# A change to a kernel

A Trainium2 kernel in Tile for eight cores. Each change is traced through the code before it is run; then its result is given, and at the end why.

## The inputs

From the reference program:

~~~python
D_MODEL = 1024
BATCH = 1
SEQ = 2048
DEPTH = 1
CHUNK = 64
N_PREV_CHUNKS = 8
BAND = N_PREV_CHUNKS + 1
D_MIX = D_MODEL
HEAD_DIM = 64
ATTN_WIDTH = D_MIX // 2
N_ATTN_HEADS = ATTN_WIDTH // HEAD_DIM
CONV_WIDTH = D_MIX // 4
CONV_K = 3
POOL_WIDTH = D_MIX - ATTN_WIDTH - CONV_WIDTH
POOL_WINDOWS = (2, 4, 8, 16)
N_POOL_GROUPS = len(POOL_WINDOWS)
POOL_GROUP = POOL_WIDTH // N_POOL_GROUPS
REL_CLIP = 128
D_IN = 3 * ATTN_WIDTH + 3 * CONV_WIDTH + POOL_WIDTH
D_FF = 4 * D_MODEL
EPS = 1e-6
NEG_INF = -1e30
kernel_name = "hybrid_chunked_attn_conv_pool_trunk"
_drawn_inputs = setup_float32
def setup_float32(seed: int = 0) -> dict:
    key = jax.random.key(0)
    ks = jax.random.split(key, 13)
    f32 = jnp.float32
    L = DEPTH
    x = jax.random.normal(ks[0], (BATCH, SEQ, D_MODEL), f32)
    norm1_g = 1.0 + 0.05 * jax.random.normal(ks[1], (L, D_MODEL), f32)
    w_in = jax.random.normal(ks[2], (L, D_MODEL, D_IN), f32) * D_MODEL ** -0.5
    q_norm_g = 1.0 + 0.05 * jax.random.normal(ks[3], (L, HEAD_DIM), f32)
    k_norm_g = 1.0 + 0.05 * jax.random.normal(ks[4], (L, HEAD_DIM), f32)
    rel_bias = 0.1 * jax.random.normal(ks[5], (L, N_ATTN_HEADS, 2 * REL_CLIP + 1), f32)
    conv_w = jax.random.normal(ks[6], (L, CONV_K, CONV_WIDTH), f32) * CONV_K ** -0.5
    pool_w = jax.random.normal(ks[7], (L, N_POOL_GROUPS, POOL_GROUP, POOL_GROUP), f32) * POOL_GROUP ** -0.5
    pool_scale = 0.5 + 0.1 * jax.random.normal(ks[8], (L, POOL_WIDTH), f32)
    w_out = jax.random.normal(ks[9], (L, D_MIX, D_MODEL), f32) * D_MIX ** -0.5
    norm2_g = 1.0 + 0.05 * jax.random.normal(ks[10], (L, D_MODEL), f32)
    w_mlp1 = jax.random.normal(ks[11], (L, D_MODEL, D_FF), f32) * D_MODEL ** -0.5
    w_mlp2 = jax.random.normal(ks[12], (L, D_FF, D_MODEL), f32) * D_FF ** -0.5
    return {"x": x, "norm1_g": norm1_g, "w_in": w_in, "q_norm_g": q_norm_g,
            "k_norm_g": k_norm_g, "rel_bias": rel_bias, "conv_w": conv_w,
            "pool_w": pool_w, "pool_scale": pool_scale, "w_out": w_out,
            "norm2_g": norm2_g, "w_mlp1": w_mlp1, "w_mlp2": w_mlp2}
def setup_float32(seed=0):
    import zlib
    import numpy as np
    out = dict(_drawn_inputs(seed))
    spreads = {}
    factors = {'q_norm_g': 8.0, 'k_norm_g': 8.0, 'rel_bias': 8.0}
    for name, (base, spread) in spreads.items():
        noise = np.random.default_rng([zlib.crc32(name.encode()), seed]).standard_normal(out[name].shape)
        drawn = base * np.exp(spread * noise) if base else spread * noise
        out[name] = __import__('jax').numpy.asarray(drawn.astype(out[name].dtype))
    for name, factor in factors.items():
        out[name] = (out[name] * factor).astype(out[name].dtype)
    return out
def setup_inputs():
    return {k: jnp.asarray(v).astype(jnp.bfloat16) for k, v in setup_float32(0).items()}
~~~

## The kernel

This version passes the check below.

~~~python
from contextlib import ExitStack
import numpy as np
import concourse.bass as bass
import concourse.tile as tile
from concourse import mybir
from concourse.libnrt import (
    PhysicalAddress,
    get_dma_mask_from_physical,
    logical_to_physical_core_id,
)
from concourse.masks import make_identity
BF = mybir.dt.bfloat16
F32 = mybir.dt.float32
ACT = mybir.ActivationFunctionType
ALU = mybir.AluOpType
POOL = mybir.EngineType.Pool
NCORE = 8
S = 2048
D = 1024
T = S // NCORE
NH = 8
DFF = 4096
EPS = 1e-6
NEG = -1e30
GROUPS = [list(range(8))]
def input_shard_spec():
    return {"x": (None, ("core_a", "core_b", "hbm"), None)}
def core_table():
    tab = np.zeros((NCORE, 128, 36), np.float32)
    tab[:, :, 0:32] = 1.0
    for t in range(2):
        for half in range(2):
            w = (2, 4, 8, 16)[2 * t + half]
            for pos in range(16):
                tab[0, 64 * half : 64 * half + 64, t * 16 + pos] = w / min(pos + 1, w)
    for r in range(NCORE):
        for hb in range(4):
            tab[r, :, 32 + hb] = 0.0 if 2 * r + hb >= 4 else NEG
    return tab
def routes(arm):
    rank = arm.logical % NCORE
    base = arm.logical - rank
    def to(q):
        dst = logical_to_physical_core_id(base + q, arm.node_id_4, trn_type="TRN2")
        return PhysicalAddress.from_phys(dst), get_dma_mask_from_physical(arm.pa.phys, dst)
    def lanes(q):
        src = logical_to_physical_core_id(base + q, arm.node_id_4, trn_type="TRN2")
        return get_dma_mask_from_physical(src, arm.pa.phys).bit_count()
    return rank, to, lanes
def kernel(tc, ins, outs):
    nc = tc.nc
    V, A, G, PE, SP = nc.vector, nc.scalar, nc.gpsimd, nc.tensor, nc.sync
    x_d = ins["x"][0]
    w_in, w_out = ins["w_in"][0], ins["w_out"][0]
    w1, w2 = ins["w_mlp1"][0], ins["w_mlp2"][0]
    out_d = outs[0][0]
    table = nc.inline_tensor(core_table(), name="core_table")
    with ExitStack() as es:
        const = es.enter_context(tc.tile_pool(name="const", bufs=1))
        wp = es.enter_context(tc.tile_pool(name="wp", bufs=11))
        act = es.enter_context(tc.tile_pool(name="act", bufs=1))
        tmp = es.enter_context(tc.tile_pool(name="tmp", bufs=2))
        psum = es.enter_context(
            tc.tile_pool(name="psum", bufs=1, space=bass.MemoryType.PSUM)
        )
        dram = es.enter_context(
            tc.tile_pool(name="dram", bufs=1, space=bass.MemoryType.DRAM)
        )
        es.enter_context(
            tc.manual_schedule(
                engines={
                    mybir.EngineType.PE, mybir.EngineType.Activation,
                    mybir.EngineType.DVE, POOL,
                }
            )
        )
        def mm_tile():
            return psum.tile([128, 512], F32, tag="mm", bufs=2, name="mm")
        def s_tile():
            return psum.tile([128, 1024], F32, tag="S", bufs=2, name="sps")
        def pt_tile():
            return psum.tile([128, 8, 128], BF, tag="PT", bufs=2, name="ptp")
        xs = act.tile([128, 2, D], BF, name="xs")
        for t in range(2):
            SP.dma_start(out=xs[:, t, :], in_=x_d[t * 128 : (t + 1) * 128, :])
        loads = []
        def behind(dma, ins, why):
            tc.add_manual_dep(
                dma.ins, ins.ins.name,
                mybir.DependencyInfo(
                    mybir.DependencyClass.Sync, mybir.DependencyReason.DATA
                ),
                reason=why,
            )
        def load(dma):
            if len(loads) >= 3:
                behind(dma, loads[-3], "a short DMA queue for small transfers")
            loads.append(dma)
            return dma
        def win_chunk(w, c, name):
            t = wp.tile([128, 8, 256], BF, tag="w", name=name)
            return t, load(SP.dma_start(
                out=t[:],
                in_=w[:, c * 256 : (c + 1) * 256].rearrange("(k p) c -> p k c", p=128),
            ))
        def wide_chunk(w, c, kh, name):
            t = wp.tile([128, 4, 512], BF, tag="w", name=name)
            return t, load(SP.dma_start(
                out=t[:],
                in_=w[kh * 512 : (kh + 1) * 512, c * 512 : (c + 1) * 512].rearrange(
                    "(k p) c -> p k c", p=128
                ),
            ))
        cst = const.tile([32, 128], BF, name="cst")
        C_G1, C_G2, C_CW, C_PS = 0, 8, 16, 22
        V.memset(cst[:].bitcast(F32), 0.0)
        A.dma_start(
            out=cst[0:8, :], in_=ins["norm1_g"][0].rearrange("(k p) -> k p", p=128)
        )
        rb = const.tile([8, 257], BF, name="rb")
        A.dma_start(out=rb[:], in_=ins["rel_bias"][0])
        wide = {}
        for c in (1, 2, 0):
            for kh in range(2):
                wide[c, kh] = wide_chunk(w_in, c, kh, "win")[0]
        win = {}
        for c in (7, 8, 9, 6):
            win[c] = win_chunk(w_in, c, "win")[0]
        epst = const.tile([128, 2], F32, name="epst")
        V.memset(epst[:], EPS)
        warm = const.tile([128, 512], BF, name="warm")
        V.memset(warm[:].bitcast(F32), 0.0)
        A.activation(out=epst[:, 1:2], in_=epst[:, 0:1], func=ACT.Sqrt)
        ident = const.tile([128, 128], BF, name="ident")
        make_identity(nc, ident[:])
        for _ in range(6):
            ps = mm_tile()
            PE.matmul(ps[:], lhsT=warm[:, 0:128], rhs=warm[:], start=True, stop=True)
        rbc = const.tile([128, 8, 1], BF, name="rbc")
        G.dma_start(
            out=rbc[:],
            in_=ins["rel_bias"][0][:, 256:257].partition_broadcast(128),
        )
        gqk = const.tile([128, 2, 64], BF, name="gqk")
        for i, name in enumerate(("q_norm_g", "k_norm_g")):
            G.dma_start(out=gqk[:, i, :], in_=ins[name][0].partition_broadcast(128))
        rv = const.tile([8, 384], BF, name="rv")
        V.memset(rv[:, 383:384], 0.0)
        V.tensor_copy(out=rv[:, 0:127], in_=rb[:, 256:257].to_broadcast([8, 127]))
        V.tensor_copy(out=rv[:, 127:383], in_=rb[:, 256:0:-1])
        rvd = dram.tile([8, 384], BF, name="rvd")
        G.dma_start(out=rvd[:], in_=rv[:])
        pid = nc.gpsimd.partition_id()
        tab = const.tile([128, 36], F32, name="tab")
        G.dma_start(
            out=tab[:],
            in_=table[bass.ds(pid, 1), :, :].rearrange("o p c -> (o p) c"),
        )
        kvh = act.tile([128, 2, 2048], BF, name="kvh")
        uzh = act.tile([128, 36], F32, name="uzh")
        G.memset(kvh[:].bitcast(F32), 0.0)
        G.memset(uzh[:], 0.0)
        col1 = tc.collective(
            replica_groups=GROUPS, sems=2, alternate_barrier_sems=True,
            shared_outs=[kvh[:], uzh[:]],
        )
        c1 = col1.__enter__()
        G.dma_start(
            out=cst[8:16, :], in_=ins["norm2_g"][0].rearrange("(k p) -> k p", p=128)
        )
        G.dma_start(
            out=cst[16:22, :], in_=ins["conv_w"][0].rearrange("i (k p) -> (i k) p", p=128)
        )
        G.dma_start(
            out=cst[22:24, :], in_=ins["pool_scale"][0].rearrange("(k p) -> k p", p=128)
        )
        flip = const.tile([128, 128], BF, name="flip")
        G.memset(flip[:], 0.0)
        G.affine_select(
            out=flip[:], in_=flip[:], compare_op=ALU.not_equal, fill=1.0, base=-127,
            pattern=[[1, 128]], channel_multiplier=1,
        )
        cT = const.tile([128, 32], F32, name="cT")
        hT = act.tile([128, 8, T], BF, name="hT")
        ctp = mm_tile()
        PE.matmul(ctp[:, 0:8], lhsT=cst[0:8, :], rhs=ident[0:8, 0:8], start=True, stop=True)
        V.tensor_copy(out=cT[:, 0:8], in_=ctp[:, 0:8])
        ss = act.tile([128, 2], F32, name="ss")
        for t in range(2):
            junk = tmp.tile([128, D], BF, name="junk", bufs=1)
            A.activation(
                out=junk[:], in_=xs[:, t, :], func=ACT.Square, accum_out=ss[:, t : t + 1]
            )
            for kh in range(2):
                tp = pt_tile()
                for k in range(4):
                    kk = 4 * kh + k
                    PE.transpose(
                        tp[:, k, :], xs[:, t, kk * 128 : (kk + 1) * 128], ident[:]
                    )
                V.tensor_tensor(
                    out=hT[:, 4 * kh : 4 * kh + 4, t * 128 : (t + 1) * 128],
                    in0=tp[:, 0:4, :],
                    in1=cT[:, 4 * kh : 4 * kh + 4].unsqueeze(2).to_broadcast([128, 4, 128]),
                    op=ALU.mult,
                )
        rap = rvd[:]
        rev = const.tile([128, 8, 256], BF, name="rev")
        A.dma_start(
            out=rev[:],
            in_=bass.AP(rap.tensor, rap.offset, [[1, 128], [384, 8], [1, 256]]),
        )
        for _ in range(2):
            ps = mm_tile()
            PE.matmul(ps[:], lhsT=warm[:, 0:128], rhs=warm[:], start=True, stop=True)
        ms = act.tile([128, 2], F32, name="ms")
        V.tensor_scalar(
            out=ms[:], in0=ss[:], scalar1=1.0 / D, scalar2=EPS, op0=ALU.mult, op1=ALU.add
        )
        ems = act.tile([128, 2], F32, name="ems")
        V.tensor_scalar(out=ems[:], in0=ms[:], scalar1=EPS, scalar2=None, op0=ALU.mult)
        rp = act.tile([128, 2, 2], F32, name="rp")
        V.reciprocal(out=rp[:, 0, :], in_=ms[:])
        A.activation(out=rp[:, 1, :], in_=rp[:, 0, :], func=ACT.Sqrt)
        qz = act.tile([128, 2, 4, 256], BF, name="qz")
        V.memset(qz[0:64, 1].bitcast(F32), 0.0)
        V.memset(qz[64:128, 0].bitcast(F32), 0.0)
        ones32 = const.tile([128, 128], F32, name="ones32")
        V.memset(ones32[:], 1.0)
        bt = act.tile([128, 2, 8, 640], BF, tag="bt_ft", name="bt")
        iw = const.tile([128, 2], F32, name="iw")
        for t in range(2):
            for hf in range(2):
                V.memset(
                    iw[64 * hf : 64 * hf + 64, t : t + 1], 1.0 / (2, 4, 8, 16)[2 * t + hf]
                )
        dg = act.tile([128, 2, 256], F32, name="dg")
        for i in range(2):
            for t in range(2):
                G.tensor_tensor(
                    out=dg[:, i, t * 128 : (t + 1) * 128], in0=ident[:],
                    in1=rp[:, i, t : t + 1].to_broadcast([128, 128]), op=ALU.mult,
                )
        mk = const.tile([128, 2, 384], BF, name="mk")
        for t in range(2):
            G.tensor_copy(
                out=mk[:, t, :].rearrange("p (b j) -> p b j", b=3),
                in_=tab[:, 32 + t : 35 + t].unsqueeze(2).to_broadcast([128, 3, 128]),
            )
            G.memset(mk[64:128, t, 0:64], NEG)
        pw = const.tile([128, 2, 128], BF, name="pw")
        G.memset(pw[:].bitcast(F32), 0.0)
        for hf in range(2):
            lo = 64 * hf
            G.dma_start(
                out=pw[lo : lo + 64, :, lo : lo + 64],
                in_=ins["pool_w"][0].rearrange("(a b) c d -> b c a d", b=2)[hf],
            )
        def two(ap):
            return ap.rearrange("p (a t) -> p a t", a=2)
        def rows_proj(dst, t, c):
            for k in range(8):
                PE.matmul(
                    dst, lhsT=hT[:, k, t * 128 : (t + 1) * 128],
                    rhs=wide[c, k // 4][:, k % 4, :], start=(k == 0), stop=(k == 7),
                )
        def heads(ap):
            return ap.rearrange("p (h c) -> p h c", h=8)
        def head_norm(ps, t, gain):
            sq = tmp.tile([128, 512], F32, name="sq")
            A.activation(out=sq[:], in_=ps, func=ACT.Square)
            src = ps
            if gain is not None:
                gp = tmp.tile([128, 512], F32, name="gp")
                V.tensor_tensor(
                    out=heads(gp[:]), in0=heads(ps),
                    in1=gain[:].to_broadcast([128, 8, 64]), op=ALU.mult,
                )
                src = gp[:]
            hs = tmp.tile([128, 8], F32, name="hs")
            V.tensor_reduce(
                out=hs[:], in_=heads(sq[:]), axis=mybir.AxisListType.X, op=ALU.add
            )
            V.tensor_scalar(
                out=hs[:], in0=hs[:], scalar1=1.0 / 64, scalar2=ems[:, t : t + 1],
                op0=ALU.mult, op1=ALU.add,
            )
            hi = tmp.tile([128, 8], F32, name="hi")
            V.reciprocal(out=hi[:], in_=hs[:])
            hr = tmp.tile([128, 8, 1], F32, name="hr")
            A.activation(out=hr[:, :, 0], in_=hi[:], func=ACT.Sqrt)
            nm = tmp.tile([128, 512], BF, name="nm")
            V.tensor_tensor(
                out=heads(nm[:]), in0=heads(src), in1=hr[:].to_broadcast([128, 8, 64]),
                op=ALU.mult,
            )
            return nm
        def flip4(nm):
            tp = pt_tile()
            for e in range(4):
                PE.transpose(tp[:, e, :], nm[:, e * 128 : (e + 1) * 128], ident[:])
            return tp
        rbf = const.tile([128, 8], F32, name="rbf")
        def bias_far(h):
            A.activation(
                out=bt[:, 0, h, 0:384], in_=mk[:, 0, :], func=ACT.Identity,
                bias=rbf[:, h : h + 1],
            )
        kv = act.tile([128, 2048], BF, name="kv")
        kT = kv[:, 0:1024].rearrange("p (a t) -> p a t", a=4)
        vN = kv[:, 1024:2048].rearrange("p (a c) -> p a c", a=2)
        kn = []
        for t in range(2):
            ps = s_tile()
            rows_proj(ps[:, 0:512], t, 1)
            kn.append(head_norm(ps[:, 0:512], t, None))
        V.tensor_copy(out=rbf[:], in_=rbc[:, :, 0])
        kvd = []
        for t in range(2):
            ps = mm_tile()
            rows_proj(ps[:], t, 2)
            tp = flip4(kn[t])
            kvd.append(A.copy(out=kT[:, :, t * 128 : (t + 1) * 128], in_=tp[:, 0:4, :]))
            V.tensor_scalar(
                out=vN[:, t, :], in0=ps[:], scalar1=rp[:, 1, t : t + 1], scalar2=None,
                op0=ALU.mult,
            )
        kv_done = kvd[1]
        for arm in tc.SwitchCoreId([POOL], n=256):
            rank, to, lanes = routes(arm)
            for step in (1, 2):
                if rank + step < NCORE:
                    pa, mask = to(rank + step)
                    c1.remote_dma(
                        kvh[:, 2 - step, :], kv[:], remote_sem=c1.sems[0],
                        pid=pa.pnc, routing_id=pa.rid, dma_engine_mask=mask,
                    )
            if rank == NCORE - 1:
                c1.wait_entry_barrier(synchronizes=[kvh[:]])
            n = sum(lanes(rank - s) for s in (1, 2) if rank >= s)
            if n:
                c1.wait_inc(c1.sems[0], n, acquire=[kvh[:]])
        G.tensor_tensor(
            out=bt[:, 1, :, 0:384],
            in0=mk[:, 1:2, :].to_broadcast([128, 8, 384]),
            in1=rbc[:].to_broadcast([128, 8, 384]), op=ALU.add,
        )
        ctp = mm_tile()
        PE.matmul(
            ctp[:, 0:24], lhsT=cst[0:32, :], rhs=ident[0:32, 8:32], start=True, stop=True
        )
        V.tensor_copy(out=cT[:, 8:32], in_=ctp[:, 0:24])
        for i in range(4):
            ps = mm_tile()
            PE.matmul(
                ps[:], lhsT=flip[:],
                rhs=rev[:, 2 * i : 2 * i + 2, :].rearrange("p h j -> p (h j)"),
                start=True, stop=True,
            )
            A.copy(
                out=bt[:, 1, 2 * i : 2 * i + 2, 384:640],
                in_=ps[:].rearrange("p (h j) -> p h j", h=2),
            )
        gq = const.tile([128, 1, 64], F32, name="gq")
        V.scalar_tensor_tensor(
            out=gq[:, 0, :], in0=gqk[:, 0, :], scalar=0.125, in1=gqk[:, 1, :],
            op0=ALU.mult, op1=ALU.mult,
        )
        qn = []
        for t in range(2):
            ps = s_tile()
            rows_proj(ps[:, 0:512], t, 0)
            qn.append(head_norm(ps[:, 0:512], t, gq))
            bias_far(t)
        def q_T(t):
            tp = flip4(qn[t])
            for hf in range(2):
                lo, hi = 64 * hf, 64 * hf + 64
                A.copy(
                    out=qz[lo:hi, hf, :, t * 128 : (t + 1) * 128], in_=tp[lo:hi, 0:4, :]
                )
        msp = mm_tile()
        PE.matmul(
            msp[:], lhsT=ones32[:], rhs=dg[:].rearrange("p a t -> p (a t)"),
            start=True, stop=True,
        )
        Rb = act.tile([128, 2, 256], F32, name="Rb")
        A.copy(out=Rb[:].rearrange("p a t -> p (a t)"), in_=msp[:])
        mixT = act.tile([128, 8, T], BF, name="mixT")
        r2b = Rb[:, 0:1, :].to_broadcast([128, 2, 256])
        r1b = Rb[:, 1:2, :].to_broadcast([128, 2, 256])
        def proj_T(dst, c):
            for j in range(2):
                for k in range(8):
                    PE.matmul(
                        dst[:, j * 256 : (j + 1) * 256],
                        lhsT=win[c][:, k, j * 128 : (j + 1) * 128],
                        rhs=hT[:, k, :],
                        start=(k == 0), stop=(k == 7),
                    )
        gcs = act.tile([128, 512], F32, name="gcs")
        ps = mm_tile()
        proj_T(ps, 7)
        q_T(0)
        V.tensor_tensor(out=two(gcs[:]), in0=two(ps[:]), in1=r2b, op=ALU.mult)
        V.memset(bt[0:64, 1, :, 576:640], NEG)
        V.tensor_copy(out=bt[:, 0, :, 512:640], in_=bt[:, 1, :, 512:640])
        V.tensor_scalar(
            out=bt[:, 0, :, 384:512], in0=bt[:, 1, :, 384:512],
            scalar1=tab[:, 35:36], scalar2=None, op0=ALU.add,
        )
        zt = act.tile([128, 2, 2 + T], F32, name="zt")
        ps = mm_tile()
        proj_T(ps, 8)
        q_T(1)
        for h in range(2, 5):
            bias_far(h)
        V.tensor_tensor(
            out=zt[:, :, 2:], in0=two(ps[:]), in1=two(gcs[:]), op=ALU.mult
        )
        ut = act.tile([128, 2, 16 + T], F32, name="ut")
        ps = mm_tile()
        proj_T(ps, 9)
        for h in range(5, 8):
            bias_far(h)
        V.tensor_tensor(out=ut[:, :, 16:], in0=two(ps[:]), in1=r1b, op=ALU.mult)
        uzo = act.tile([128, 36], F32, name="uzo")
        V.tensor_copy(out=two(uzo[:, 0:32]), in_=ut[:, :, T : T + 16])
        V.tensor_copy(out=two(uzo[:, 32:36]), in_=zt[:, :, T : T + 2])
        conv_y = [act.tile([128, T], F32, name=f"cvy{j}") for j in range(2)]
        def conv(j, lo, hi):
            cw = lambda i: cT[:, C_CW + 2 * i + j : C_CW + 2 * i + j + 1]
            ya = tmp.tile([128, T], F32, name="cva")
            V.tensor_scalar(
                out=ya[:, lo:hi], in0=zt[:, j, lo:hi], scalar1=cw(0), scalar2=None,
                op0=ALU.mult,
            )
            for i, yb in ((1, tmp.tile([128, T], F32, name="cvb")), (2, conv_y[j])):
                V.scalar_tensor_tensor(
                    out=yb[:, lo:hi], in0=zt[:, j, lo + i : hi + i], scalar=cw(i),
                    in1=ya[:, lo:hi], op0=ALU.mult, op1=ALU.add,
                )
                ya = yb
        for j in range(2):
            conv(j, 2, T)
        for arm in tc.SwitchCoreId([POOL], n=256):
            rank, to, lanes = routes(arm)
            if rank + 1 < NCORE:
                pa, mask = to(rank + 1)
                c1.remote_dma(
                    uzh[:], uzo[:], remote_sem=c1.sems[1],
                    pid=pa.pnc, routing_id=pa.rid, dma_engine_mask=mask,
                )
            if rank >= 1:
                c1.wait_inc(c1.sems[1], lanes(rank - 1), acquire=[uzh[:]])
        col1.__exit__(None, None, None)
        gbs = act.tile([128, 512], F32, name="gbs")
        ps = mm_tile()
        proj_T(ps, 6)
        V.tensor_tensor(out=two(gbs[:]), in0=two(ps[:]), in1=r1b, op=ALU.mult)
        def after_kv(dma):
            behind(dma, kv_done, "weights behind the K and V exchange")
        for c in range(2):
            for kh in range(2):
                wide[3 + c, kh], d_ = wide_chunk(w_out, c, kh, "wo")
                after_kv(d_)
        w1c = []
        for c in range(16):
            t_, d_ = win_chunk(w1, c, "w1c")
            after_kv(d_)
            w1c.append(t_)
        w2c = {}
        for dh in range(2):
            for c in range(8):
                w2c[dh, c] = wide_chunk(w2, dh, c, "w2c")[0]
        def halo_in():
            G.tensor_copy(out=zt[:, :, 0:2], in_=two(uzh[:, 32:36]))
            G.tensor_copy(out=ut[:, :, 0:16], in_=two(uzh[:, 0:32]))
        def pool_sums(j):
            w0 = (2, 8)[j]
            cur, off = ut[:, j, :], 0
            s = 1
            while s < w0:
                nxt = tmp.tile([128, 16 + T], F32, name=f"pl{s}", bufs=1)
                G.tensor_tensor(
                    out=nxt[:, off + s :], in0=cur[:, off + s :],
                    in1=cur[:, off : 16 + T - s], op=ALU.add,
                )
                off += s
                s *= 2
                cur = nxt[:, :]
            big = tmp.tile([128, 16 + T], F32, name="plb")
            G.tensor_copy(out=big[0:64, 16:], in_=cur[0:64, 16:])
            G.tensor_tensor(
                out=big[64:128, 16:], in0=cur[64:128, 16:],
                in1=cur[64:128, 16 - s : 16 + T - s], op=ALU.add,
            )
            G.tensor_tensor(
                out=big[:, 16:32], in0=big[:, 16:32], in1=tab[:, j * 16 : j * 16 + 16],
                op=ALU.mult,
            )
            return big
        pl_m, pl_ps = {}, {}
        def pool_mean(j, big):
            mt = pl_m[j] = tmp.tile([128, T], BF, name="plm")
            V.scalar_tensor_tensor(
                out=mt[:], in0=big[:, 16:], scalar=iw[:, j : j + 1], in1=ut[:, j, 16:],
                op0=ALU.mult, op1=ALU.subtract,
            )
        def pool_mm(j):
            ps = pl_ps[j] = mm_tile()
            PE.matmul(ps[:, 0:T], lhsT=pw[:, j, :], rhs=pl_m[j][:], start=True, stop=True)
        def pool_out(j):
            A.mul(
                out=mixT[:, 6 + j, :], in_=pl_ps[j][:, 0:T],
                mul=cT[:, C_PS + j : C_PS + j + 1],
            )
        def conv_gate(j):
            G.tensor_tensor(
                out=mixT[:, 4 + j, :], in0=conv_y[j][:], in1=gbs[:, j * T : (j + 1) * T],
                op=ALU.mult,
            )
        x1 = act.tile([128, 2, D], F32, name="x1")
        h2T = act.tile([128, 8, T], BF, name="h2T")
        ss2 = act.tile([128, 2], F32, name="ss2")
        ops = {}
        def out_mm(t, c2, steps):
            if 0 in steps:
                ops[t, c2] = mm_tile()
            for i in steps:
                e = (4 + i) % 8
                PE.matmul(
                    ops[t, c2][:], lhsT=mixT[:, e, t * 128 : (t + 1) * 128],
                    rhs=wide[3 + c2, e // 4][:, e % 4, :], start=(i == 0), stop=(i == 7),
                )
        def out_res(t, c2):
            half = slice(c2 * 512, (c2 + 1) * 512)
            V.tensor_tensor(
                out=x1[:, t, half], in0=ops[t, c2][:], in1=xs[:, t, half], op=ALU.add
            )
            xb = tmp.tile([128, 512], BF, name="x1b")
            A.copy(out=xb[:], in_=x1[:, t, half])
            return xb
        def out_proj(t, c2):
            out_mm(t, c2, range(8))
            return out_res(t, c2)
        def to_h2T(t, c2, xb):
            tp = pt_tile()
            for k in range(4):
                PE.transpose(tp[:, k, :], xb[:, k * 128 : (k + 1) * 128], ident[:])
            g0 = C_G2 + 4 * c2
            V.tensor_tensor(
                out=h2T[:, 4 * c2 : 4 * c2 + 4, t * 128 : (t + 1) * 128], in0=tp[:, 0:4, :],
                in1=cT[:, g0 : g0 + 4].unsqueeze(2).to_broadcast([128, 4, 128]),
                op=ALU.mult,
            )
        def sumsq2(t):
            junk = tmp.tile([128, D], BF, name="junk", bufs=1)
            A.activation(
                out=junk[:], in_=x1[:, t, :], func=ACT.Square, accum_out=ss2[:, t : t + 1]
            )
        def k_slice(hp, b):
            if b < 4:
                off = hp * 256 + (b % 2) * 128
                return kvh[:, b // 2, off : off + 128]
            return kT[:, hp, (b - 4) * 128 : (b - 3) * 128]
        def v_slice(h, b):
            if b < 4:
                off = 1024 + (b % 2) * 512 + h * 64
                return kvh[:, b // 2, off : off + 64]
            return vN[:, b - 4, h * 64 : h * 64 + 64]
        units = [(t, h) for t in range(2) for h in range(NH)]
        NU = len(units)
        ssum = [tmp.tile([128, 8], F32, name=f"ssum{t}", bufs=1) for t in range(2)]
        sps, prs, tps, pTs, oacc, yas = {}, {}, {}, {}, {}, {}
        def scores(i):
            t, h = units[i]
            hp, hf = h // 2, h % 2
            sps[i] = s_tile()
            for b in (4, 3, 2, 1, 0):
                PE.matmul(
                    sps[i][:, b * 128 : (b + 1) * 128],
                    lhsT=qz[:, hf, hp, t * 128 : (t + 1) * 128],
                    rhs=k_slice(hp, t + b), start=True, stop=True,
                )
        sbs = {}
        def row_max(i):
            t, h = units[i]
            sb = tmp.tile([128, 640], F32, name="sb", bufs=2)
            nmx = tmp.tile([128, 1], F32, name="nmx", bufs=4)
            V.tensor_tensor_reduce(
                out=sb[:], in0=sps[i][:, 0:640], in1=bt[:, t, h, :], scale=-1.0,
                scalar=3.0e38, op0=ALU.add, op1=ALU.min, accum_out=nmx[:],
            )
            sbs[i] = sb, nmx
        def exps(i):
            t, h = units[i]
            sb, nmx = sbs[i]
            prs[i] = tmp.tile([128, 640], BF, name="pr", bufs=3)
            A.activation(
                out=prs[i][:], in_=sb[:], func=ACT.Exp, scale=-1.0, bias=nmx[:],
                accum_out=ssum[t][:, h : h + 1],
            )
        def transposes(i):
            tps[i] = pt_tile()
            for b in range(5):
                PE.transpose(
                    tps[i][:, b, :], prs[i][:, b * 128 : (b + 1) * 128], ident[:]
                )
        def copies(i):
            pTs[i] = tmp.tile([128, 5, 128], BF, name="pT", bufs=4)
            if i % 5 in (0, 2, 4):
                V.tensor_copy(out=pTs[i][:], in_=tps[i][:, 0:5, :])
            else:
                A.copy(out=pTs[i][:], in_=tps[i][:, 0:5, :])
        def pv(i):
            t, h = units[i]
            if h == 0:
                oacc[t] = mm_tile()
            for b in range(5):
                PE.matmul(
                    oacc[t][:, h * 64 : h * 64 + 64], lhsT=pTs[i][:, b, :],
                    rhs=v_slice(h, t + b), start=(b == 0), stop=(b == 4),
                )
        def y_scale(t):
            rs = tmp.tile([128, 8, 1], F32, name="rs")
            V.reciprocal(out=rs[:, :, 0], in_=ssum[t][:])
            yas[t] = tmp.tile([128, 512], BF, name="ya")
            V.tensor_tensor(
                out=heads(yas[t][:]), in0=heads(oacc[t][:]),
                in1=rs[:].to_broadcast([128, 8, 64]), op=ALU.mult,
            )
        def y_T(t):
            tp = flip4(yas[t])
            A.copy(out=mixT[:, 0:4, t * 128 : (t + 1) * 128], in_=tp[:, 0:4, :])
        halo_in()
        bigs = [pool_sums(j) for j in range(2)]
        xb = {}
        scores(0)
        scores(1)
        for i in range(NU + 3):
            if i < NU:
                row_max(i)
            if 2 <= i < NU + 2:
                copies(i - 2)
            if i < NU:
                exps(i)
            if 1 <= i <= NU:
                transposes(i - 1)
            if i + 2 < NU:
                scores(i + 2)
            if i >= 3:
                pv(i - 3)
            if i == 5:
                for j in range(2):
                    conv(j, 0, 2)
                for j in range(2):
                    conv_gate(j)
            if i in (6, 7):
                pool_mean(i - 6, bigs[i - 6])
            if i in (7, 8):
                pool_mm(i - 7)
            if i in (8, 9):
                pool_out(i - 8)
            if i == 10:
                y_scale(0)
            if i == 11:
                y_T(0)
            if 10 <= i < 14:
                out_mm(0, 0, [i - 10])
            if 14 <= i < 18:
                out_mm(0, 0, [i - 10])
        xb[0, 0] = out_res(0, 0)
        y_scale(1)
        xb[0, 1] = out_proj(0, 1)
        to_h2T(0, 0, xb[0, 0])
        y_T(1)
        xb[1, 0] = out_proj(1, 0)
        to_h2T(0, 1, xb[0, 1])
        xb[1, 1] = out_proj(1, 1)
        fT = act.tile([128, 32, T], BF, tag="bt_ft", name="fT")
        def m1(dst, c, t0, n):
            for j in range(2):
                for k in range(8):
                    PE.matmul(
                        dst[:, j * 256 + t0 : j * 256 + t0 + n],
                        lhsT=w1c[c][:, k, j * 128 : (j + 1) * 128],
                        rhs=h2T[:, k, t0 : t0 + n],
                        start=(k == 0), stop=(k == 7),
                    )
        def m1_out(src, c):
            rl = tmp.tile([128, 512], F32, name="rl")
            A.activation(out=rl[:], in_=src, func=ACT.Relu)
            return V.tensor_tensor(
                out=fT[:, 2 * c : 2 * c + 2, :].rearrange("p a t -> p (a t)"),
                in0=rl[:], in1=rl[:], op=ALU.mult,
            )
        first = [s_tile(), s_tile()]
        m1(first[0], 0, 0, 128)
        to_h2T(1, 0, xb[1, 0])
        m1(first[1], 1, 0, 128)
        to_h2T(1, 1, xb[1, 1])
        for c in range(2):
            m1(first[c], c, 128, 128)
            m1_out(first[c][:, 0:512], c)
        for t in range(2):
            sumsq2(t)
        inv2 = act.tile([128, 2], F32, name="inv2")
        V.tensor_scalar(
            out=inv2[:], in0=ss2[:], scalar1=1.0 / D, scalar2=EPS, op0=ALU.mult, op1=ALU.add
        )
        V.reciprocal(out=inv2[:], in_=inv2[:])
        for c in range(2, 16):
            ps = mm_tile()
            m1(ps, c, 0, 256)
            m1_out(ps[:], c)
        NP = 5
        gath = [
            act.tile([128, 7, 512 if i < 3 else 256], BF, name=f"gath{i}")
            for i in range(NP)
        ]
        for g in gath:
            G.memset(g[:].bitcast(F32), 0.0)
        col2 = tc.collective(
            replica_groups=GROUPS, sems=NP, alternate_barrier_sems=True, shared_outs=[g[:] for g in gath]
        )
        c2 = col2.__enter__()
        pieces = [(0, 0, 0, 512), (1, 0, 0, 512), (0, 1, 0, 512), (1, 1, 0, 256), (1, 1, 256, 256)]
        for i, (t, dh, c0, n) in enumerate(pieces):
            ps = mm_tile()
            for f in range(32):
                PE.matmul(
                    ps[:, 0:n], lhsT=fT[:, f, t * 128 : (t + 1) * 128],
                    rhs=w2c[dh, f // 4][:, f % 4, c0 : c0 + n],
                    start=(f == 0), stop=(f == 31),
                )
            col = dh * 512 + c0
            yo = act.tile([128, n], BF, name=f"yo{i}")
            V.scalar_tensor_tensor(
                out=yo[:], in0=ps[:, 0:n], scalar=inv2[:, t : t + 1],
                in1=x1[:, t, col : col + n], op0=ALU.mult, op1=ALU.add,
            )
            for arm in tc.SwitchCoreId([POOL], n=256):
                rank, to, lanes = routes(arm)
                if rank:
                    pa, mask = to(0)
                    c2.remote_dma(
                        gath[i][:, rank - 1, :], yo[:], remote_sem=c2.sems[i],
                        pid=pa.pnc, routing_id=pa.rid, dma_engine_mask=mask,
                    )
                else:
                    if i == 0:
                        c2.wait_entry_barrier(synchronizes=[gath[0][:]])
                    c2.wait_inc(
                        c2.sems[i], sum(lanes(r) for r in range(1, NCORE)),
                        acquire=[gath[i][:]],
                    )
            SP.dma_start(out=out_d[t * 128 : (t + 1) * 128, col : col + n], in_=yo[:])
            SP.dma_start(
                out=out_d.rearrange("(r a p) c -> a p r c", a=2, p=128)[
                    t, :, 1:8, col : col + n
                ],
                in_=gath[i][:],
            )
        col2.__exit__(None, None, None)
~~~

## The check

Each version is built for the chip and then run in the instruction-level simulator with its race detector on. The run must end, and the outputs must be finite and agree with the reference within bounds. A version can fail by a data race, a semaphore race, a deadlock, NaN or inf, wrong values, a read of memory that it has not written, or a refusal by the build. The simulator fills memory that was never written with NaN and refuses most reads of bytes that still belong to an earlier tile. Tile gives a tile its slot at its first write; tiles of one tag take their slots in the order in which the code first writes them, while other ready work may be reordered; a deadlock over slots is found when the kernel is built.

## Change 1, to the kernel above

~~~diff
--- before.py
+++ after.py
@@ -80,6 +80,8 @@
             return psum.tile([128, 1024], F32, tag="S", bufs=2, name="sps")
         def pt_tile():
             return psum.tile([128, 8, 128], BF, tag="PT", bufs=2, name="ptp")
+        def pt32_tile():
+            return psum.tile([128, 512], F32, tag="PT", bufs=2, name="pt32")
         xs = act.tile([128, 2, D], BF, name="xs")
         for t in range(2):
             SP.dma_start(out=xs[:, t, :], in_=x_d[t * 128 : (t + 1) * 128, :])
@@ -248,14 +250,6 @@
                 in_=tab[:, 32 + t : 35 + t].unsqueeze(2).to_broadcast([128, 3, 128]),
             )
             G.memset(mk[64:128, t, 0:64], NEG)
-        pw = const.tile([128, 2, 128], BF, name="pw")
-        G.memset(pw[:].bitcast(F32), 0.0)
-        for hf in range(2):
-            lo = 64 * hf
-            G.dma_start(
-                out=pw[lo : lo + 64, :, lo : lo + 64],
-                in_=ins["pool_w"][0].rearrange("(a b) c d -> b c a d", b=2)[hf],
-            )
         def two(ap):
             return ap.rearrange("p (a t) -> p a t", a=2)
         def rows_proj(dst, t, c):
@@ -300,12 +294,6 @@
             for e in range(4):
                 PE.transpose(tp[:, e, :], nm[:, e * 128 : (e + 1) * 128], ident[:])
             return tp
-        rbf = const.tile([128, 8], F32, name="rbf")
-        def bias_far(h):
-            A.activation(
-                out=bt[:, 0, h, 0:384], in_=mk[:, 0, :], func=ACT.Identity,
-                bias=rbf[:, h : h + 1],
-            )
         kv = act.tile([128, 2048], BF, name="kv")
         kT = kv[:, 0:1024].rearrange("p (a t) -> p a t", a=4)
         vN = kv[:, 1024:2048].rearrange("p (a c) -> p a c", a=2)
@@ -314,7 +302,6 @@
             ps = s_tile()
             rows_proj(ps[:, 0:512], t, 1)
             kn.append(head_norm(ps[:, 0:512], t, None))
-        V.tensor_copy(out=rbf[:], in_=rbc[:, :, 0])
         kvd = []
         for t in range(2):
             ps = mm_tile()
@@ -337,21 +324,27 @@
                     )
             if rank == NCORE - 1:
                 c1.wait_entry_barrier(synchronizes=[kvh[:]])
-            n = sum(lanes(rank - s) for s in (1, 2) if rank >= s)
-            if n:
-                c1.wait_inc(c1.sems[0], n, acquire=[kvh[:]])
-        G.tensor_tensor(
-            out=bt[:, 1, :, 0:384],
-            in0=mk[:, 1:2, :].to_broadcast([128, 8, 384]),
-            in1=rbc[:].to_broadcast([128, 8, 384]), op=ALU.add,
-        )
-        ctp = mm_tile()
-        PE.matmul(
-            ctp[:, 0:24], lhsT=cst[0:32, :], rhs=ident[0:32, 8:32], start=True, stop=True
-        )
-        V.tensor_copy(out=cT[:, 8:32], in_=ctp[:, 0:24])
-        for i in range(4):
-            ps = mm_tile()
+        for t in range(2):
+            G.tensor_tensor(
+                out=bt[:, t, :, 0:384],
+                in0=mk[:, t : t + 1, :].to_broadcast([128, 8, 384]),
+                in1=rbc[:].to_broadcast([128, 8, 384]), op=ALU.add,
+            )
+        pw = const.tile([128, 2, 128], BF, name="pw")
+        G.memset(pw[:].bitcast(F32), 0.0)
+        for hf in range(2):
+            lo = 64 * hf
+            G.dma_start(
+                out=pw[lo : lo + 64, :, lo : lo + 64],
+                in_=ins["pool_w"][0].rearrange("(a b) c d -> b c a d", b=2)[hf],
+            )
+        gq = const.tile([128, 1, 64], F32, name="gq")
+        V.scalar_tensor_tensor(
+            out=gq[:, 0, :], in0=gqk[:, 0, :], scalar=0.125, in1=gqk[:, 1, :],
+            op0=ALU.mult, op1=ALU.mult,
+        )
+        def bias_near(i):
+            ps = pt32_tile()
             PE.matmul(
                 ps[:], lhsT=flip[:],
                 rhs=rev[:, 2 * i : 2 * i + 2, :].rearrange("p h j -> p (h j)"),
@@ -361,17 +354,13 @@
                 out=bt[:, 1, 2 * i : 2 * i + 2, 384:640],
                 in_=ps[:].rearrange("p (h j) -> p h j", h=2),
             )
-        gq = const.tile([128, 1, 64], F32, name="gq")
-        V.scalar_tensor_tensor(
-            out=gq[:, 0, :], in0=gqk[:, 0, :], scalar=0.125, in1=gqk[:, 1, :],
-            op0=ALU.mult, op1=ALU.mult,
-        )
         qn = []
         for t in range(2):
             ps = s_tile()
             rows_proj(ps[:, 0:512], t, 0)
             qn.append(head_norm(ps[:, 0:512], t, gq))
-            bias_far(t)
+            for i in (2 * t, 2 * t + 1):
+                bias_near(i)
         def q_T(t):
             tp = flip4(qn[t])
             for hf in range(2):
@@ -379,6 +368,11 @@
                 A.copy(
                     out=qz[lo:hi, hf, :, t * 128 : (t + 1) * 128], in_=tp[lo:hi, 0:4, :]
                 )
+        ctp = mm_tile()
+        PE.matmul(
+            ctp[:, 0:24], lhsT=cst[0:32, :], rhs=ident[0:32, 8:32], start=True, stop=True
+        )
+        V.tensor_copy(out=cT[:, 8:32], in_=ctp[:, 0:24])
         msp = mm_tile()
         PE.matmul(
             msp[:], lhsT=ones32[:], rhs=dg[:].rearrange("p a t -> p (a t)"),
@@ -413,38 +407,37 @@
         ps = mm_tile()
         proj_T(ps, 8)
         q_T(1)
-        for h in range(2, 5):
-            bias_far(h)
         V.tensor_tensor(
             out=zt[:, :, 2:], in0=two(ps[:]), in1=two(gcs[:]), op=ALU.mult
         )
+        conv_y = [act.tile([128, T], F32, name=f"cvy{j}") for j in range(2)]
+        def conv(eng, j, lo, hi):
+            cw = lambda i: cT[:, C_CW + 2 * i + j : C_CW + 2 * i + j + 1]
+            ya = tmp.tile([128, T], F32, name="cva")
+            eng.tensor_scalar(
+                out=ya[:, lo:hi], in0=zt[:, j, lo:hi], scalar1=cw(0), scalar2=None,
+                op0=ALU.mult,
+            )
+            for i, yb in ((1, tmp.tile([128, T], F32, name="cvb")), (2, conv_y[j])):
+                eng.scalar_tensor_tensor(
+                    out=yb[:, lo:hi], in0=zt[:, j, lo + i : hi + i], scalar=cw(i),
+                    in1=ya[:, lo:hi], op0=ALU.mult, op1=ALU.add,
+                )
+                ya = yb
+        conv(V, 0, 2, T)
         ut = act.tile([128, 2, 16 + T], F32, name="ut")
         ps = mm_tile()
         proj_T(ps, 9)
-        for h in range(5, 8):
-            bias_far(h)
         V.tensor_tensor(out=ut[:, :, 16:], in0=two(ps[:]), in1=r1b, op=ALU.mult)
         uzo = act.tile([128, 36], F32, name="uzo")
         V.tensor_copy(out=two(uzo[:, 0:32]), in_=ut[:, :, T : T + 16])
         V.tensor_copy(out=two(uzo[:, 32:36]), in_=zt[:, :, T : T + 2])
-        conv_y = [act.tile([128, T], F32, name=f"cvy{j}") for j in range(2)]
-        def conv(j, lo, hi):
-            cw = lambda i: cT[:, C_CW + 2 * i + j : C_CW + 2 * i + j + 1]
-            ya = tmp.tile([128, T], F32, name="cva")
-            V.tensor_scalar(
-                out=ya[:, lo:hi], in0=zt[:, j, lo:hi], scalar1=cw(0), scalar2=None,
-                op0=ALU.mult,
-            )
-            for i, yb in ((1, tmp.tile([128, T], F32, name="cvb")), (2, conv_y[j])):
-                V.scalar_tensor_tensor(
-                    out=yb[:, lo:hi], in0=zt[:, j, lo + i : hi + i], scalar=cw(i),
-                    in1=ya[:, lo:hi], op0=ALU.mult, op1=ALU.add,
-                )
-                ya = yb
-        for j in range(2):
-            conv(j, 2, T)
+        conv(V, 1, 2, T)
         for arm in tc.SwitchCoreId([POOL], n=256):
             rank, to, lanes = routes(arm)
+            n = sum(lanes(rank - s) for s in (1, 2) if rank >= s)
+            if n:
+                c1.wait_inc(c1.sems[0], n, acquire=[kvh[:]])
             if rank + 1 < NCORE:
                 pa, mask = to(rank + 1)
                 c1.remote_dma(
@@ -455,9 +448,6 @@
                 c1.wait_inc(c1.sems[1], lanes(rank - 1), acquire=[uzh[:]])
         col1.__exit__(None, None, None)
         gbs = act.tile([128, 512], F32, name="gbs")
-        ps = mm_tile()
-        proj_T(ps, 6)
-        V.tensor_tensor(out=two(gbs[:]), in0=two(ps[:]), in1=r1b, op=ALU.mult)
         def after_kv(dma):
             behind(dma, kv_done, "weights behind the K and V exchange")
         for c in range(2):
@@ -503,7 +493,7 @@
         pl_m, pl_ps = {}, {}
         def pool_mean(j, big):
             mt = pl_m[j] = tmp.tile([128, T], BF, name="plm")
-            V.scalar_tensor_tensor(
+            G.scalar_tensor_tensor(
                 out=mt[:], in0=big[:, 16:], scalar=iw[:, j : j + 1], in1=ut[:, j, 16:],
                 op0=ALU.mult, op1=ALU.subtract,
             )
@@ -515,6 +505,19 @@
                 out=mixT[:, 6 + j, :], in_=pl_ps[j][:, 0:T],
                 mul=cT[:, C_PS + j : C_PS + j + 1],
             )
+        gb_ps = {}
+        def gate_mm(i):
+            if i == 0:
+                gb_ps[0] = mm_tile()
+            for n in (2 * i, 2 * i + 1):
+                j, k = n // 8, n % 8
+                PE.matmul(
+                    gb_ps[0][:, j * 256 : (j + 1) * 256],
+                    lhsT=win[6][:, k, j * 128 : (j + 1) * 128], rhs=hT[:, k, :],
+                    start=(k == 0), stop=(k == 7),
+                )
+        def gate_out():
+            V.tensor_tensor(out=two(gbs[:]), in0=two(gb_ps[0][:]), in1=r1b, op=ALU.mult)
         def conv_gate(j):
             G.tensor_tensor(
                 out=mixT[:, 4 + j, :], in0=conv_y[j][:], in1=gbs[:, j * T : (j + 1) * T],
@@ -528,7 +531,7 @@
             if 0 in steps:
                 ops[t, c2] = mm_tile()
             for i in steps:
-                e = (4 + i) % 8
+                e = (4 * t + i) % 8
                 PE.matmul(
                     ops[t, c2][:], lhsT=mixT[:, e, t * 128 : (t + 1) * 128],
                     rhs=wide[3 + c2, e // 4][:, e % 4, :], start=(i == 0), stop=(i == 7),
@@ -609,7 +612,7 @@
                 )
         def copies(i):
             pTs[i] = tmp.tile([128, 5, 128], BF, name="pT", bufs=4)
-            if i % 5 in (0, 2, 4):
+            if i % 3 != 1:
                 V.tensor_copy(out=pTs[i][:], in_=tps[i][:, 0:5, :])
             else:
                 A.copy(out=pTs[i][:], in_=tps[i][:, 0:5, :])
@@ -634,7 +637,9 @@
             tp = flip4(yas[t])
             A.copy(out=mixT[:, 0:4, t * 128 : (t + 1) * 128], in_=tp[:, 0:4, :])
         halo_in()
-        bigs = [pool_sums(j) for j in range(2)]
+        for j in range(2):
+            pool_mean(j, pool_sums(j))
+            conv(G, j, 0, 2)
         xb = {}
         scores(0)
         scores(1)
@@ -651,25 +656,22 @@
                 scores(i + 2)
             if i >= 3:
                 pv(i - 3)
-            if i == 5:
-                for j in range(2):
-                    conv(j, 0, 2)
+            if i < 8:
+                gate_mm(i)
+            if i == 8:
+                gate_out()
                 for j in range(2):
                     conv_gate(j)
-            if i in (6, 7):
-                pool_mean(i - 6, bigs[i - 6])
-            if i in (7, 8):
-                pool_mm(i - 7)
-            if i in (8, 9):
-                pool_out(i - 8)
+            if i in (9, 10):
+                pool_mm(i - 9)
+            if i in (10, 11):
+                pool_out(i - 10)
             if i == 10:
                 y_scale(0)
             if i == 11:
                 y_T(0)
-            if 10 <= i < 14:
-                out_mm(0, 0, [i - 10])
-            if 14 <= i < 18:
-                out_mm(0, 0, [i - 10])
+            if i >= 12:
+                out_mm(0, 0, [i - 12] if i < NU + 2 else [6, 7])
         xb[0, 0] = out_res(0, 0)
         y_scale(1)
         xb[0, 1] = out_proj(0, 1)
~~~

### Trace

1. The hunks, in order.
 - `pt32_tile`: a [128,512] F32 PSUM tile under tag `PT`, bufs=2.
 - `pw`: its memset and two loads move after the first core switch.
 - `rbf`, `bias_far` and every call to it go. One G add per t now fills `bt[:, t, :, 0:384]`.
 - The wait on `c1.sems[0]` moves from the first switch to the head of the second.
 - The `cT[:, 8:32]` product moves below `q_T`, and `gq` moves up.
 - `bias_near(i)` replaces the loop of four flip matmuls, on `PT` instead of `mm`.
 - `conv` takes an engine: V for columns 2..T, G for 0..2. `pool_mean` moves to G.
 - Projection 6 becomes `gate_mm(0..7)` plus `gate_out` inside the attention loop, with one `mm` tile.
 - `out_mm` uses `e = (4 * t + i) % 8` and a new schedule. `copies` uses `i % 3 != 1`. The pool steps run two or three trips later.

2. PSUM space. `mm` is 2 × 2 KiB, `S` is 2 × 4 KiB and `PT` is 2 × 2 KiB, which makes 8 banks. An F32 [128,512] tile is 2048 bytes, and the bf16 [128,8,128] tile is also 2048. No bank is added, and one bias matmul fills exactly one bank, the 512-column limit that the Trainium skill (PSUM) states.

3. Can `PT` block PE at `bias_near`? The order of `PT` tiles is kn0, kn1, near0, near1, near2, near3, then `q_T`. near0 needs the A copy of kn0 into `kT`, emitted earlier on A. near2 needs the A copy of near0, which follows the Square and the Sqrt of q0. That Sqrt waits for V's `gp`, reduce and reciprocal on q0, whose PE product precedes near0. No arrow points back to near2. `rev` comes from an A DMA emitted far earlier. The PE order is free of a cycle.

4. The bias table. For both t, G writes `mk[:, t] + rbc` into columns 0:384. For t=0 this is the sum that `bias_far` formed from `rbf`, a copy of `rbc`. Columns 384:640 of t=1 come from `bias_near(0..3)`, heads 2i and 2i+1, so heads 0..7 are covered. V then places NEG in `bt[0:64, 1, :, 576:640]`, copies 512:640 to t=0 and forms 384:512 with `tab[:, 35:36]`. All 640 columns of both t exist before `row_max(0)`. No use of `rbf` remains. `rbc` and `mk` have writers before the add. This closes with identical values.

5. Does moving the `sems[0]` wait create a cycle or a race? Rank r sends `kv` to r+1 and r+2 in the first switch, with no data wait before it. Rank 7 sends nothing and still calls `c1.wait_entry_barrier`. In the second switch rank r waits `n` = lanes from r-1 and r-2; for rank 1 only s=1 counts, for rank 0 n=0. Those sends do not depend on any second-switch step of their senders, so the chain ends. Rank 1 then sends `uzh` and waits on `sems[1]`, a different semaphore. Each semaphore keeps one wait with its full total, so no other increment can meet it.

6. Is `kvh` used between the two switches? G's adds and the `pw` load touch other tiles. The first reads are in `scores(0)` through `k_slice`, after `acquire=[kvh[:]]` in the second switch. The memset of `kvh` precedes the collective's entry. Rank 0 reads its zeros. `kv` is never rewritten, so the sends read stable bytes.

7. `cT` and `conv`. `V.tensor_copy(out=cT[:, 8:32]...)` still precedes `conv(V, 0, 2, T)`, and `cst` rows 8..23 were loaded by G DMAs, rows 24..31 by the memset. For i=2, `zt[:, j, 4:T+2]` is within 258 columns, written by the product with `gcs`. `conv(G, j, 0, 2)` reads `zt` 0..4 after `halo_in` wrote 0:2. `conv_y[j]` gets 2..256 from V and 0..2 from G, hence is whole before `conv_gate` at i=8. The `cva` and `cvb` tiles occur four times over two slots; the third waits for V's first chain, which waits for nothing on G's tail.

8. The operands of the moved G instructions: `big`, `ut`, `iw`, `zt`, `cT`, `conv_y`, `plm`, `cva` and `cvb` are all SBUF, so the Trainium skill's ban on GpSimd touching PSUM is kept. Scalars are F32 [128,1], outputs bf16 or F32. Is `scalar_tensor_tensor` itself accepted on this engine? The GPSIMD page lists `tensor_tensor`, `tensor_copy`, `memset` and `iota`; the Trainium skill does not say that this form is legal there, nor that it is refused. The kernel before the change used only tensor–tensor, copy, memset and select forms on G, and even wrote `dg` with a broadcast operand. This stays an open risk of a build refusal, not a finding.

9. G-to-G dependencies. `pool_sums(0)` then `pool_mean(0)`, then `conv(G,0)`: each reads the same partitions that its producer wrote, and Tile issues the waits. `pl1` has bufs=1 and is reused by j=1 after j=0's reads on the same queue. `plm` has two slots and two tiles.

10. `gate_mm`. i=0 gives n=0,1 (j=0, k=0,1); i=3 gives n=6,7 and ends j=0; i=4 opens j=1 with start; i=7 gives n=14,15. The start of j=1 clears only bits over the bank (the Trainium skill, PSUM), and j=0 is complete by then, so its data stays. All 512 columns are written before `gate_out` at i=8.

11. `mm` slots by hand. gb at i=0, oacc[0] at i=3 (`pv(0)`), both live until i=8. `gate_out` on V frees gb; pool ps0 takes a slot at i=9. At i=10 ps1 needs `pool_out(0)` on A or `y_scale(0)` on V. `pool_out(0)` needs only ps0; `y_scale(0)` needs `pv(7)`, issued earlier on PE in trip 10. At i=11 `pv(8)` opens oacc[1], for which those two releases leave a slot. At i=12 ops[0,0] takes the slot that `pool_out(1)` at i=11 frees. After the loop `out_res(0,0)` frees one before `out_proj(0,1)` needs it. No cycle under a ring or a free list.

12. Weight slots. `win[6]` is the 10th of the 11 `w` slots and is now held until i=7. Tile 11 is free at once, and tiles 12..20 take the six `wide` and the three `win` 7, 8, 9 slots. A ring gives `win[6]`'s slot to tile 21, a `w1c` chunk that is needed only after the attention loop. `w_out` is tiles 11..14. No PE instruction before `gate_mm(7)` needs a tile behind `win[6]`.

13. `out_mm(0,0)`: i=12..17 gives steps 0..5 and i=18 gives 6 and 7, all eight, with start at 0 and stop at 7. For t=0, e=i: e 0..3 come from `y_T(0)` at i=11, e 4,5 from `conv_gate` at i=8, e 6,7 from `pool_out` at i=10 and 11. For t=1, e starts at 4 and reaches attention last, after `y_T(1)`. `wide[3 + c2, e // 4][:, e % 4]` still matches e.

14. `copies` only moves evacuations between V and A; every `pT` is still written. `pw` is written by G before `pool_mm(0)` at i=9, including its zeros.

15. Weighing: the synchronisation, slots, coverage and values close. The riskiest access is the `kvh` read in `scores`, closed by `c1.wait_inc(c1.sems[0], n, acquire=[kvh[:]])` in the second switch. What remains is whether the build takes `G.scalar_tensor_tensor`; nothing printed decides that. The forecast is a pass, with a build refusal as the main alternative.

Verdict before the run: it passes the check (chance of passing: 66 in 100).

### Result

The version was refused by the build.

~~~text
ValueError: I-1705: Engine Pool is invalid for TensorScalarPtr instruction. Must be DVE. A scalar_tensor_tensor runs only on the Vector engine (DVE), and the compiler refuses the program. Use nc.vector.scalar_tensor_tensor
~~~

## Trying a fix

The message refuses a TensorScalarPtr instruction on engine Pool and says that scalar_tensor_tensor runs only on DVE. Step 8 left this open. Two places issue it there: `pool_mean`, whose call the change turned from V to G, and `conv(G, j, 0, 2)`, whose loop issues `eng.scalar_tensor_tensor` twice for each j. That makes six instructions over both j. The message does not say which was met first. `eng.tensor_scalar` in `conv` also takes a pointer scalar; the message does not say whether that call is refused on G. A repair can form the same products and sums from instructions that G already runs. `G.tensor_tensor` with a `to_broadcast` operand is such a form, printed at `dg`. Returning the work to V would also build, but would undo the move that the change made.

~~~diff
--- before.py
+++ after.py
@@ -415,13 +415,28 @@
             cw = lambda i: cT[:, C_CW + 2 * i + j : C_CW + 2 * i + j + 1]
             ya = tmp.tile([128, T], F32, name="cva")
-            eng.tensor_scalar(
-                out=ya[:, lo:hi], in0=zt[:, j, lo:hi], scalar1=cw(0), scalar2=None,
-                op0=ALU.mult,
-            )
+            if eng is V:
+                V.tensor_scalar(
+                    out=ya[:, lo:hi], in0=zt[:, j, lo:hi], scalar1=cw(0), scalar2=None,
+                    op0=ALU.mult,
+                )
+            else:
+                G.tensor_tensor(
+                    out=ya[:, lo:hi], in0=zt[:, j, lo:hi],
+                    in1=cw(0).to_broadcast([128, hi - lo]), op=ALU.mult,
+                )
             for i, yb in ((1, tmp.tile([128, T], F32, name="cvb")), (2, conv_y[j])):
-                eng.scalar_tensor_tensor(
-                    out=yb[:, lo:hi], in0=zt[:, j, lo + i : hi + i], scalar=cw(i),
-                    in1=ya[:, lo:hi], op0=ALU.mult, op1=ALU.add,
-                )
+                if eng is V:
+                    V.scalar_tensor_tensor(
+                        out=yb[:, lo:hi], in0=zt[:, j, lo + i : hi + i], scalar=cw(i),
+                        in1=ya[:, lo:hi], op0=ALU.mult, op1=ALU.add,
+                    )
+                else:
+                    G.tensor_tensor(
+                        out=yb[:, lo:hi], in0=zt[:, j, lo + i : hi + i],
+                        in1=cw(i).to_broadcast([128, hi - lo]), op=ALU.mult,
+                    )
+                    G.tensor_tensor(
+                        out=yb[:, lo:hi], in0=yb[:, lo:hi], in1=ya[:, lo:hi], op=ALU.add
+                    )
                 ya = yb
         conv(V, 0, 2, T)
@@ -494,7 +509,10 @@
         def pool_mean(j, big):
             mt = pl_m[j] = tmp.tile([128, T], BF, name="plm")
-            G.scalar_tensor_tensor(
-                out=mt[:], in0=big[:, 16:], scalar=iw[:, j : j + 1], in1=ut[:, j, 16:],
-                op0=ALU.mult, op1=ALU.subtract,
+            G.tensor_tensor(
+                out=big[:, 16:], in0=big[:, 16:],
+                in1=iw[:, j : j + 1].to_broadcast([128, T]), op=ALU.mult,
+            )
+            G.tensor_tensor(
+                out=mt[:], in0=big[:, 16:], in1=ut[:, j, 16:], op=ALU.subtract
             )
         def pool_mm(j):
~~~

No G instruction is left that takes a pointer scalar. The intermediates stay F32, and no tile is added: the products land in `big` and `yb`, which no other reader needs before the second step. Tile orders the in-place steps, as it already does for `big[:, 16:32]`. The first refusal may hide a slot deadlock or a race in the rest of the change, but the traced `mm`, `PT` and weight orders hold, so a pass is likely. Chance of passing: 83 in 100.

The patched version passed the check.

The run confirms that the patched version builds and passes the check; it was not run on a chip. The patch cures the fault for the check and keeps both moves to G. It gives up the fused form: fourteen G instructions do the work of eight. The change away from `eng.tensor_scalar` on G was not tested alone, so its need is not proven. No other printed place needs mending.

## Why change 1 failed

The rule comes from the build's message: a `scalar_tensor_tensor` runs only on the Vector engine, wherever its operands lie. Before the change these lines were safe because `conv` and `pool_mean` named V outright. The engine argument `eng` then let one body reach either engine. The sums themselves were never at fault: written as tensor–tensor products and sums, they are accepted on G.

On a chip. The build refuses this version, so no program exists and nothing reaches a chip.

The trace in hindsight. Step 8 met the exact place and let it go: "This stays an open risk of a build refusal, not a finding." It checked memory (no PSUM) and dtypes, and treated engine legality as undecidable. Yet the printed kernel held the strongest evidence: before the change every `scalar_tensor_tensor` in it was on V (`gq`, `conv`, `pool_mean`, `yo`), which step 8 did not note, while G, as it did note, ran only tensor–tensor, copy, memset and select compute. The Trainium skill's VectorE page lists `scalar_tensor_tensor` among the forms whose SBUF start partitions the compiler compares; that points to the risk without proving it. A chance of 66 gave that risk too little weight.

Step 5 reads `c1.wait_inc` as a wait executed inside the switch. By itself it declares a coming count; later readers of `kvh`, such as `scores`, wait for it. The conclusion stands, because nothing in the sends depends on it. Step 5 also says that rank 1 sends `uzh`; the code sends `uzo`, and `uzh` is the tile on the next rank that receives it. Step 1 says that the pool steps run two or three trips later; in fact `pool_mm` and `pool_out` run two trips later, `conv_gate` three, and `pool_mean` moves ahead of the loop. The counts in steps 2, 10, 12 and 13 recheck correctly.

To carry over. When a change moves a compute instruction from Vector to GpSimd, check that the instruction form itself is allowed on that engine, besides its operands: by the message, `scalar_tensor_tensor` runs only on the Vector engine, also when reached through an engine argument such as `eng`.
